# Delta-rule triangular inverse: building the per-level masked matrices on GpSimd instead of VectorE

A Trainium2 kernel in raw Bass, reviewed for correctness before it was run.

## The reference

~~~python
import math
import jax, jax.numpy as jnp
from jax import lax
import numpy as np
D_MODEL = 1024
BATCH = 1
SEQ = 256
DEPTH = 2
DEC_BATCH = 8
DEC_SEQ = 4
PAST_LEN = 1024
PAGE_SIZE = 128
N_EVEN = (DEPTH + 1) // 2
N_ODD = DEPTH // 2
H_A = 8
D_A = 64
Q_BLOCK = 128
MIX_A = H_A * D_A
H_B = 4
DK_B = 128
DV_B = 128
CONV_W = 4
DELTA_CHUNK = 64
CONV_DIM = H_B * (2 * DK_B + DV_B)
MIX_B = H_B * DV_B
MIX_EVEN = MIX_A + MIX_B
EVEN_WIDTHS = (MIX_A, MIX_A, MIX_A, H_A, CONV_DIM, H_B, H_B, MIX_B)
EVEN_PROJ = MIX_A * 3 + H_A + CONV_DIM + 2 * H_B + MIX_B
D_C = 2 * D_MODEL
H_C = 8
GD_C = D_C // H_C
CHUNK_C = 128
N_GROUPS = 4
EXPERTS_PER_GROUP = 8
N_EXPERTS = N_GROUPS * EXPERTS_PER_GROUP
TOP_K_INNER = 2
D_EXPERT = 256
EPS = 1e-6
kernel_name = 'fox_deltanet_gmlp_hmoe_step'
def rms_norm(x, w):
    xf = x.astype(jnp.float32)
    y = xf * lax.rsqrt(jnp.mean(xf * xf, axis=-1, keepdims=True) + EPS)
    return (y * w.astype(jnp.float32)).astype(x.dtype)
def layer_norm(x, w, b):
    xf = x.astype(jnp.float32)
    mu = jnp.mean(xf, axis=-1, keepdims=True)
    xc = xf - mu
    y = xc * lax.rsqrt(jnp.mean(xc * xc, axis=-1, keepdims=True) + EPS)
    return (y * w.astype(jnp.float32) + b.astype(jnp.float32)).astype(x.dtype)
def l2_normalize(x):
    return x * lax.rsqrt(jnp.sum(x * x, axis=-1, keepdims=True) + EPS)
def split_cols(z, widths):
    out, start = [], 0
    for w in widths:
        out.append(z[..., start:start + w])
        start += w
    return out
def causal_conv(xc, w):
    L = xc.shape[1] - (CONV_W - 1)
    out = xc[:, 0:L] * w[0]
    for i in range(1, CONV_W):
        out = out + xc[:, i:i + L] * w[i]
    return out
def fox_prompt(q, k, v, logf):
    n, L, H, D = q.shape
    scale = D ** -0.5
    c = jnp.swapaxes(jnp.cumsum(logf, axis=1), 1, 2)
    kpos = jnp.arange(L)
    def block(i):
        start = i * Q_BLOCK
        qb = lax.dynamic_slice_in_dim(q, start, Q_BLOCK, axis=1)
        cq = lax.dynamic_slice_in_dim(c, start, Q_BLOCK, axis=2)
        s = jnp.einsum('nqhd,nkhd->nhqk', qb, k).astype(jnp.float32) * scale
        s = s + cq[..., :, None] - c[:, :, None, :]
        qpos = start + jnp.arange(Q_BLOCK)
        s = jnp.where(kpos[None, :] <= qpos[:, None], s, -jnp.inf)
        p = jax.nn.softmax(s, axis=-1).astype(v.dtype)
        return jnp.einsum('nhqk,nkhd->nqhd', p, v)
    out = lax.map(block, jnp.arange(L // Q_BLOCK))
    return jnp.moveaxis(out, 0, 1).reshape(n, L, H, D)
def fox_sample(q, k, v, logf, k_past, v_past, logf_past):
    n, Q, H, D = q.shape
    P = k_past.shape[1]
    scale = D ** -0.5
    c_past = jnp.cumsum(logf_past.astype(jnp.float32), axis=1)
    c_new = c_past[:, -1:] + jnp.cumsum(logf, axis=1)
    cq = jnp.swapaxes(c_new, 1, 2)
    s_past = jnp.einsum('nqhd,nkhd->nhqk', q, k_past).astype(jnp.float32) * scale
    s_past = s_past + cq[..., :, None] - jnp.swapaxes(c_past, 1, 2)[:, :, None, :]
    s_new = jnp.einsum('nqhd,nkhd->nhqk', q, k).astype(jnp.float32) * scale
    s_new = s_new + cq[..., :, None] - cq[:, :, None, :]
    causal = jnp.arange(Q)[:, None] >= jnp.arange(Q)[None, :]
    s_new = jnp.where(causal, s_new, -jnp.inf)
    p = jax.nn.softmax(jnp.concatenate([s_past, s_new], axis=-1), axis=-1)
    return (jnp.einsum('nhqk,nkhd->nqhd', p[..., :P].astype(v.dtype), v_past)
            + jnp.einsum('nhqk,nkhd->nqhd', p[..., P:].astype(v.dtype), v))
def gated_delta_chunked(q, k, v, g, beta, s0):
    n, L = q.shape[0], q.shape[1]
    C = DELTA_CHUNK
    pad = (-L) % C
    nc = (L + pad) // C
    def to_chunks(a):
        a = jnp.pad(a, [(0, 0), (0, pad)] + [(0, 0)] * (a.ndim - 2))
        a = a.reshape((n, nc, C) + a.shape[2:])
        return jnp.swapaxes(jnp.moveaxis(a, 1, 0), 2, 3)
    qc, kc, vc, gch, bc = to_chunks(q), to_chunks(k), to_chunks(v), to_chunks(g), to_chunks(beta)
    gc = jnp.cumsum(gch, axis=-1)
    idx = jnp.arange(C)
    incl = idx[:, None] >= idx[None, :]
    strict = idx[:, None] > idx[None, :]
    decay = jnp.exp(jnp.where(incl, gc[..., :, None] - gc[..., None, :], -jnp.inf))
    kb = kc * bc[..., None]
    vb = vc * bc[..., None]
    a_mat = jnp.where(strict, jnp.einsum('...id,...jd->...ij', kb, kc) * decay, 0.0)
    eye = jnp.broadcast_to(jnp.eye(C, dtype=jnp.float32), a_mat.shape)
    t_mat = lax.linalg.triangular_solve(a_mat, eye, left_side=True, lower=True, unit_diagonal=True)
    w_v = jnp.einsum('...ij,...je->...ie', t_mat, vb)
    w_k = jnp.einsum('...ij,...jd->...id', t_mat, kb * jnp.exp(gc)[..., None])
    qk = jnp.where(incl, jnp.einsum('...id,...jd->...ij', qc, kc) * decay, 0.0)
    q_dec = qc * jnp.exp(gc)[..., None]
    k_dec = kc * jnp.exp(gc[..., -1:] - gc)[..., None]
    g_last = jnp.exp(gc[..., -1])
    def step(S, xs):
        w_v_c, w_k_c, qk_c, q_dec_c, k_dec_c, gl = xs
        v_new = w_v_c - jnp.einsum('nhcd,nhde->nhce', w_k_c, S)
        o = jnp.einsum('nhcd,nhde->nhce', q_dec_c, S) + jnp.einsum('nhij,nhje->nhie', qk_c, v_new)
        S = S * gl[..., None, None] + jnp.einsum('nhcd,nhce->nhde', k_dec_c, v_new)
        return S, o
    s_final, o = lax.scan(step, s0, (w_v, w_k, qk, q_dec, k_dec, g_last))
    o = jnp.moveaxis(jnp.swapaxes(o, 2, 3), 0, 1).reshape(n, nc * C, H_B, v.shape[-1])
    return o[:, :L], s_final
def even_mixer(h, conv_prefix, s0, past, w_in, w_out, f_bias, conv_w, a_log, dt_bias, o_norm_w):
    n, L, _ = h.shape
    z = jnp.einsum('nld,dc->nlc', h, w_in)
    qa, ka, va, fa, qkv_b, a_b, b_b, g_b = split_cols(z, EVEN_WIDTHS)
    q = qa.reshape(n, L, H_A, D_A)
    k = ka.reshape(n, L, H_A, D_A)
    v = va.reshape(n, L, H_A, D_A)
    logf = jax.nn.log_sigmoid(fa.astype(jnp.float32) + f_bias.astype(jnp.float32))
    if past is None:
        o_a = fox_prompt(q, k, v, logf)
    else:
        o_a = fox_sample(q, k, v, logf, *past)
    xc = jnp.concatenate([conv_prefix.astype(qkv_b.dtype), qkv_b], axis=1)
    new_conv = xc[:, L:]
    conv = jax.nn.silu(causal_conv(xc, conv_w)).astype(jnp.float32)
    qd, kd, vd = split_cols(conv, (H_B * DK_B, H_B * DK_B, H_B * DV_B))
    qd = l2_normalize(qd.reshape(n, L, H_B, DK_B)) * (DK_B ** -0.5)
    kd = l2_normalize(kd.reshape(n, L, H_B, DK_B))
    vd = vd.reshape(n, L, H_B, DV_B)
    g = -jnp.exp(a_log.astype(jnp.float32)) * jax.nn.softplus(a_b.astype(jnp.float32) + dt_bias.astype(jnp.float32))
    beta = jax.nn.sigmoid(b_b.astype(jnp.float32))
    o_b, s_new = gated_delta_chunked(qd, kd, vd, g, beta, s0.astype(jnp.float32))
    o_b = rms_norm(o_b, o_norm_w) * jax.nn.silu(g_b.astype(jnp.float32).reshape(n, L, H_B, DV_B))
    mixed = jnp.concatenate([o_a.reshape(n, L, MIX_A), o_b.reshape(n, L, MIX_B).astype(h.dtype)], axis=-1)
    out = jnp.einsum('nlc,cd->nld', mixed, w_out)
    return out, k, v, logf, s_new, new_conv
def odd_mixer(h, w_in, ln_w, ln_b, w_s, b_s, w_out):
    n, L, _ = h.shape
    z = jax.nn.gelu(jnp.einsum('nld,dc->nlc', h, w_in), approximate=False)
    u, v = z[..., :D_C], z[..., D_C:]
    v = layer_norm(v, ln_w, ln_b)
    pad = (-L) % CHUNK_C
    nc = (L + pad) // CHUNK_C
    vb = jnp.pad(v, ((0, 0), (0, pad), (0, 0))).reshape(n, nc, CHUNK_C, H_C, GD_C)
    idx = jnp.arange(CHUNK_C)
    w_m = jnp.where(idx[:, None] >= idx[None, :], w_s, 0.0).astype(v.dtype)
    mixed = jnp.einsum('hts,ncshd->ncthd', w_m, vb) + jnp.swapaxes(b_s, 0, 1)[None, None, :, :, None]
    mixed = mixed.reshape(n, nc * CHUNK_C, D_C)[:, :L]
    out = jnp.einsum('nlc,cd->nld', u * mixed, w_out)
    return out, v
def hier_moe(h, w_rg, w_re, w_gate, w_up, w_down):
    pg_logits = jnp.einsum('nld,dg->nlg', h, w_rg).astype(jnp.float32)
    pg = jax.nn.softmax(pg_logits, axis=-1)
    g_sel = jnp.argmax(pg_logits, axis=-1)
    p_sel = jnp.take_along_axis(pg, g_sel[..., None], axis=-1)[..., 0]
    le = jnp.einsum('nld,de->nle', h, w_re).astype(jnp.float32)
    le = le.reshape(le.shape[:-1] + (N_GROUPS, EXPERTS_PER_GROUP))
    le_sel = jnp.take_along_axis(le, g_sel[..., None, None], axis=2)[..., 0, :]
    top_v, top_i = lax.top_k(le_sel, TOP_K_INNER)
    weights = p_sel[..., None] * jax.nn.softmax(top_v, axis=-1)
    expert_idx = g_sel[..., None] * EXPERTS_PER_GROUP + top_i
    gates = jnp.sum(jax.nn.one_hot(expert_idx, N_EXPERTS, dtype=jnp.float32) * weights[..., None], axis=-2)
    hg = jnp.einsum('nld,edf->nlef', h, w_gate)
    hu = jnp.einsum('nld,edf->nlef', h, w_up)
    act = jax.nn.silu(hg) * hu * gates.astype(h.dtype)[..., None]
    return jnp.einsum('nlef,efd->nld', act, w_down)
def setup_inputs(seed: int = 0) -> dict:
    key = jax.random.key(seed)
    ks = jax.random.split(key, 32)
    f32 = jnp.float32
    n_pages = PAST_LEN // PAGE_SIZE
    n_used = DEC_BATCH * n_pages
    n_pool = n_used + max(1, n_used // 4)
    def nrm(k, shape, scale):
        return jax.random.normal(k, shape, f32) * scale
    x_prompt = nrm(ks[0], (BATCH, SEQ, D_MODEL), 1.0)
    x_sample = nrm(ks[1], (DEC_BATCH, DEC_SEQ, D_MODEL), 1.0)
    cache_k = nrm(ks[2], (N_EVEN, n_pool, PAGE_SIZE, H_A, D_A), 1.0)
    cache_v = nrm(ks[3], (N_EVEN, n_pool, PAGE_SIZE, H_A, D_A), 1.0)
    cache_logf = jax.nn.log_sigmoid(nrm(ks[4], (N_EVEN, n_pool, PAGE_SIZE, H_A), 1.0) + 3.0)
    state_delta = nrm(ks[5], (N_EVEN, DEC_BATCH, H_B, DK_B, DV_B), 0.1)
    state_conv = nrm(ks[6], (N_EVEN, DEC_BATCH, CONV_W - 1, CONV_DIM), 1.0)
    page_table = jax.random.permutation(ks[7], n_pool)[:n_used].reshape(DEC_BATCH, n_pages).astype(jnp.int32)
    norm_mix = 1.0 + nrm(ks[8], (DEPTH, D_MODEL), 0.02)
    norm_ffn = 1.0 + nrm(ks[9], (DEPTH, D_MODEL), 0.02)
    norm_final = 1.0 + nrm(ks[10], (D_MODEL,), 0.02)
    w_in_even = nrm(ks[11], (N_EVEN, D_MODEL, EVEN_PROJ), D_MODEL ** -0.5)
    w_out_even = nrm(ks[12], (N_EVEN, MIX_EVEN, D_MODEL), MIX_EVEN ** -0.5)
    fox_forget_bias = jax.random.uniform(ks[13], (N_EVEN, H_A), f32, minval=1.0, maxval=4.0)
    dn_conv_w = nrm(ks[14], (N_EVEN, CONV_W, CONV_DIM), CONV_W ** -0.5)
    dn_a_log = jnp.log(jax.random.uniform(ks[15], (N_EVEN, H_B), f32, minval=1.0, maxval=16.0))
    dt = jnp.exp(jax.random.uniform(ks[16], (N_EVEN, H_B), f32, minval=math.log(1e-3), maxval=math.log(1e-1)))
    dn_dt_bias = dt + jnp.log(-jnp.expm1(-dt))
    dn_norm_w = 1.0 + nrm(ks[17], (N_EVEN, DV_B), 0.02)
    w_in_odd = nrm(ks[18], (N_ODD, D_MODEL, 2 * D_C), D_MODEL ** -0.5)
    gm_ln_w = 1.0 + nrm(ks[19], (N_ODD, D_C), 0.02)
    gm_ln_b = nrm(ks[20], (N_ODD, D_C), 0.02)
    gm_spatial_w = nrm(ks[21], (N_ODD, H_C, CHUNK_C, CHUNK_C), CHUNK_C ** -0.5)
    gm_spatial_b = 1.0 + nrm(ks[22], (N_ODD, H_C, CHUNK_C), 0.02)
    w_out_odd = nrm(ks[23], (N_ODD, D_C, D_MODEL), D_C ** -0.5)
    moe_router_group = nrm(ks[24], (DEPTH, D_MODEL, N_GROUPS), D_MODEL ** -0.5)
    moe_router_expert = nrm(ks[25], (DEPTH, D_MODEL, N_EXPERTS), D_MODEL ** -0.5)
    moe_w_gate = nrm(ks[26], (DEPTH, N_EXPERTS, D_MODEL, D_EXPERT), D_MODEL ** -0.5)
    moe_w_up = nrm(ks[27], (DEPTH, N_EXPERTS, D_MODEL, D_EXPERT), D_MODEL ** -0.5)
    moe_w_down = nrm(ks[28], (DEPTH, N_EXPERTS, D_EXPERT, D_MODEL), D_EXPERT ** -0.5)
    return {'x_prompt': x_prompt, 'x_sample': x_sample, 'cache_k': cache_k, 'cache_v': cache_v,
            'cache_logf': cache_logf, 'state_delta': state_delta, 'state_conv': state_conv,
            'page_table': page_table, 'norm_mix': norm_mix, 'norm_ffn': norm_ffn, 'norm_final': norm_final,
            'w_in_even': w_in_even, 'w_out_even': w_out_even, 'fox_forget_bias': fox_forget_bias,
            'dn_conv_w': dn_conv_w, 'dn_a_log': dn_a_log, 'dn_dt_bias': dn_dt_bias, 'dn_norm_w': dn_norm_w,
            'w_in_odd': w_in_odd, 'gm_ln_w': gm_ln_w, 'gm_ln_b': gm_ln_b, 'gm_spatial_w': gm_spatial_w,
            'gm_spatial_b': gm_spatial_b, 'w_out_odd': w_out_odd, 'moe_router_group': moe_router_group,
            'moe_router_expert': moe_router_expert, 'moe_w_gate': moe_w_gate, 'moe_w_up': moe_w_up,
            'moe_w_down': moe_w_down}
def reference(x_prompt, x_sample, cache_k, cache_v, cache_logf, state_delta, state_conv, page_table,
              norm_mix, norm_ffn, norm_final, w_in_even, w_out_even, fox_forget_bias, dn_conv_w,
              dn_a_log, dn_dt_bias, dn_norm_w, w_in_odd, gm_ln_w, gm_ln_b, gm_spatial_w, gm_spatial_b,
              w_out_odd, moe_router_group, moe_router_expert, moe_w_gate, moe_w_up, moe_w_down):
    n_p = x_prompt.shape[0]
    n_s = x_sample.shape[0]
    past_len = page_table.shape[1] * cache_k.shape[2]
    xp, xs = x_prompt, x_sample
    kp, vp, lfp, sdp, scp = [], [], [], [], []
    ksm, vsm, lfs, sds, scs = [], [], [], [], []
    chunk_v = []
    for layer in range(DEPTH):
        hp = rms_norm(xp, norm_mix[layer])
        hs = rms_norm(xs, norm_mix[layer])
        if layer % 2 == 0:
            e = layer // 2
            prm = (w_in_even[e], w_out_even[e], fox_forget_bias[e], dn_conv_w[e], dn_a_log[e],
                   dn_dt_bias[e], dn_norm_w[e])
            conv0 = jnp.zeros((n_p, CONV_W - 1, CONV_DIM), xp.dtype)
            s0 = jnp.zeros((n_p, H_B, DK_B, DV_B), jnp.float32)
            mp, k1, v1, lf1, sd1, sc1 = even_mixer(hp, conv0, s0, None, *prm)
            past = (cache_k[e, page_table].reshape(n_s, past_len, H_A, D_A),
                    cache_v[e, page_table].reshape(n_s, past_len, H_A, D_A),
                    cache_logf[e, page_table].reshape(n_s, past_len, H_A))
            ms, k2, v2, lf2, sd2, sc2 = even_mixer(hs, state_conv[e], state_delta[e], past, *prm)
            kp.append(k1); vp.append(v1); lfp.append(lf1); sdp.append(sd1); scp.append(sc1)
            ksm.append(k2); vsm.append(v2); lfs.append(lf2); sds.append(sd2); scs.append(sc2)
        else:
            o = layer // 2
            prm = (w_in_odd[o], gm_ln_w[o], gm_ln_b[o], gm_spatial_w[o], gm_spatial_b[o], w_out_odd[o])
            mp, _ = odd_mixer(hp, *prm)
            ms, v_rows = odd_mixer(hs, *prm)
            chunk_v.append(v_rows)
        xp = xp + mp
        xs = xs + ms
        mprm = (moe_router_group[layer], moe_router_expert[layer], moe_w_gate[layer], moe_w_up[layer],
                moe_w_down[layer])
        xp = xp + hier_moe(rms_norm(xp, norm_ffn[layer]), *mprm)
        xs = xs + hier_moe(rms_norm(xs, norm_ffn[layer]), *mprm)
    y_prompt = rms_norm(xp, norm_final)
    y_sample = rms_norm(xs, norm_final)
    return (y_prompt, y_sample, jnp.stack(kp), jnp.stack(vp), jnp.stack(lfp), jnp.stack(sdp), jnp.stack(scp),
            jnp.stack(ksm), jnp.stack(vsm), jnp.stack(lfs), jnp.stack(sds), jnp.stack(scs), jnp.stack(chunk_v))
_drawn_inputs = setup_inputs
def setup_inputs(seed=0):
    import zlib
    import numpy as np
    out = dict(_drawn_inputs(seed))
    spreads = {}
    factors = {'norm_final': 8.526, 'gm_ln_w': 8.554, 'gm_ln_b': 8.414}
    for name, (base, spread) in spreads.items():
        noise = np.random.default_rng([zlib.crc32(name.encode()), seed]).standard_normal(out[name].shape)
        drawn = base * np.exp(spread * noise) if base else spread * noise
        out[name] = __import__('jax').numpy.asarray(drawn.astype(out[name].dtype))
    for name, factor in factors.items():
        out[name] = (out[name] * factor).astype(out[name].dtype)
    return out
~~~

## The kernel before

This version passed the check below.

Parts that the change does not touch are left out, as marked.

~~~python
from contextlib import ExitStack
import concourse.bass as bass
from concourse import mybir
F32 = mybir.dt.float32
I32 = mybir.dt.int32
ALU = mybir.AluOpType
ACT = mybir.ActivationFunctionType
AX = mybir.AxisListType
P = 128
D = 1024
KD = D // P
TP, NB, QS = 256, 8, 4
TS = NB * QS
T = TP + TS
TOK = [(0, 128), (128, 128), (256, TS)]
EPS = 1e-6
HA, DA = 8, 64
NPAIR = HA // 2
NPAGE, PG = 8, 128
HB, DB = 4, 128
CW = 4
NCT = 12
XC = (CW - 1) + TP + NB * (CW - 1 + QS)
XS = CW - 1 + TP
BIG = 1.0e30
NG, EG = 4, 8
NE = NG * EG
DE = 256
FT = DE // P
EC = 32
CS = 2 * EC
QE = P // EC
ECODE = 512
NOWHERE = 1.0e6
QC = D // 4
ROUNDS = (TP + TS) // EC
NQ = NE // QE
PC = 2 * NQ + 1
SMALL, REST = 8, 7
SLOTS = 8
MSLOTS, RSLOTS = 3 * QE, 18
UNIT = 2048
EVEN_UNITS, ODD_UNITS, MOE_UNITS = 18, 24, MSLOTS * NQ
X_TURN = 2
DC = 2048
NU = DC // P
HC = 8
SEMS = """x_loaded small_loaded rest_loaded pagetab_loaded ss_done rms_done h_ready hT_ps hT_dve hT_act
# ... lines 49 to 53 left out
 s0_loaded dl_sq dl_ss_ps dl_rms dl_qk dl_tok_ps dl_tok dl_R_ps dl_eR dl_cols_ps dl_cols dl_dt dl_dtx dl_kk_ps dl_kk
 dl_mt dl_u_ps dl_u dl_t_ps dl_t dl_scaled dl_w_ps dl_w dl_qdec   dl_s_ps dl_s
 dl_o_ps dl_o dl_osq dl_oss_ps dl_orms dl_mixed dl_vexp dl_su_ps dl_su dl_st_out
  x_new ws_loaded ws_ps ws_done   gm_v_ps gm_v gm_u_ps gm_u gm_sum gm_sq
# ... lines 58 to 63 left out
def build(nc, t):
    ctx = ExitStack()
    with ctx:
        def sb(name, shape, dt=F32):
            return ctx.enter_context(nc.sbuf_tensor(name, shape, dt))
        s = Named({n: ctx.enter_context(nc.semaphore(n)) for n in SEMS})
        s_w = [ctx.enter_context(nc.semaphore(f"w_slot{i}")) for i in range(RSLOTS)]
        s_k = [ctx.enter_context(nc.semaphore(f"k_slot{i}")) for i in range(4)]
        s_v = [ctx.enter_context(nc.semaphore(f"v_quad{i}")) for i in range(2)]
        ps = ctx.enter_context(nc.psum_tensor("ps", [P, 8, 512], F32))
# ... lines 74 to 83 left out
        negq, negT = neg2[:, 0:P], neg2[:, P:2 * P]
        lvl = sb("lvl", [P, 7, P])
        msk = sb("msk", [TS, 4, TS])
        bsel = sb("bsel", [P, NB])
# ... lines 88 to 142 left out
        A = 10692
# ... lines 144 to 164 left out
        dDT = dU
        dMT = wk(A + 1536, 3, HB, P)
        dT = wk(A + 3072, 3, HB, P)
        wqf = wk(A, HB * 2 * NB * (TS + QS))
# ... lines 169 to 171 left out
        vexp = wk(A, NB, P)
        dLT = wk(A + 4608, 3, HB, P)
        dQK = wk(A + 6144, 3, HB, P)
        dTT = wk(A + 7680, 3, HB, P)
# ... lines 176 to 179 left out
        vdt = htok[:, :, 512:1024].rearrange("p t (h e) -> p t h e", h=HB)
        vb, wkT, wv = vdt, dT, dLT
        kbe = wk(4096, 3, HB, P)
        osr = wk(4096, T)
# ... lines 184 to 199 left out
        M = (RSLOTS - SLOTS) * UNIT
# ... lines 201 to 213 left out
        nfw = ring[:, 12, 0:D]
        lvf = lvl[:, :, :].rearrange("p a b -> p (a b)")
        pl = lvf[:, 0:3 * (P + EC)].rearrange("p (t c) -> p t c", t=3)
        hot_code, hot_x = lvf[:, 480:512], lvf[:, 512:608].rearrange("p (t c) -> p t c", t=3)
# ... lines 218 to 242 left out
        WG, WU, WD = t["moe_w_gate"], t["moe_w_up"], t["moe_w_down"]
        COLS = [1544 + c * 256 for c in range(6)] + [3088, 3344] + [c * 256 for c in range(6)]
        even_src = [w_in[:, :, c:c + 256] for c in COLS] + [w_oe[:, 2 * i:2 * i + 2, :] for i in range(4)]
        odd_src = [w_io[:, :, DC + 256 * i:DC + 256 * (i + 1)] for i in range(8)] \
            + [w_io[:, :, 256 * i:256 * (i + 1)] for i in range(8)] + [w_oo[:, 2 * i:2 * i + 2, :] for i in range(8)]
        def kview(u):
            return ring[:, u % SLOTS, :].rearrange("p (k c) -> p k c", k=KD)
        def cview(u):
            return ring[:, u % SLOTS, :].rearrange("p (c d) -> p c d", c=2)
        def oslot(j):
            return j % SLOTS
        def oview(j):
            return ring[:, oslot(j), :].rearrange("p (c d) -> p c d", c=2)
        RL = MOE_UNITS // MSLOTS
        HOT_AT = MSLOTS * (X_TURN + 1)
        SEQ = [("unit", u) for u in range(HOT_AT)] + [("hot", i) for i in range(3)] + [None] \
            + [("unit", u) for u in range(HOT_AT, MOE_UNITS)]
        in_slot = [[w for p, w in enumerate(SEQ) if w and p % RSLOTS == sl] for sl in range(RSLOTS)]
        def place(what):
            sl = SEQ.index(what) % RSLOTS
            return sl, in_slot[sl].index(what)
        def moe_slot(r, u):
            return place(("unit", u))[0] if isinstance(r, int) else u % MSLOTS
        def slot_loads(sl, layer):
            own = len(in_slot[sl]) + ((ROUNDS - 1) * RL if sl < MSLOTS else 0)
            if sl >= SLOTS:
                return layer * own
            return len(range(sl, EVEN_UNITS, SLOTS)) + layer * (own + ODD_UNITS // SLOTS)
        def wait_even(eng, u):
            eng.wait_ge(s_w[u % SLOTS], 16 * (u // SLOTS + 1))
        def wait_odd(eng, j):
            eng.wait_ge(s_w[oslot(j)], 16 * (slot_loads(oslot(j), 1) - ODD_UNITS // SLOTS + j // SLOTS + 1))
        def wait_first(eng, layer, what):
            sl, i = place(what)
            eng.wait_ge(s_w[sl], 16 * (slot_loads(sl, layer) + i + 1))
        def wait_moe(eng, layer, r, u):
            if isinstance(r, int):
                wait_first(eng, layer, ("unit", u))
            else:
                sl = u % MSLOTS
                eng.wait_ge(s_w[sl], 16 * (slot_loads(sl, layer) + len(in_slot[sl]) - RL + u // MSLOTS + 1) + r * (16 * RL))
        def more(eng, layer):
            eng.wait_ge(s.flag_ready, layer + 1)
            return eng.value_load(flag[0:1, layer:layer + 1], min_val=0, max_val=1)
        SPLIT = NQ - 2
        def past(layer, r, per, n):
            return r * per + (layer * ROUNDS * per + n)
        def skip_rounds(eng):
            for sm_, per in ((s.g_ps, KD * NQ), (s.gu_ps, NQ), (s.t_ps, NQ), (s.dn_ps, NQ), (s.o_ps, 5 * NQ),
                             (s.xga, 4 * NQ), (s.xgd, 4 * NQ), (s.at_ev, NQ), (s.silu, NQ), (s.act, NQ),
                             (s.y_ev, 2 * NQ), (s.p_rdy, NQ), (s.pw_rdy, NQ), (s.xadd, 5 * NQ)):
                eng.wait_ge(sm_, per)
                eng.sem_inc(sm_, (ROUNDS - 1) * per)
            eng.wait_ge(s.p_chain, PC - 1)
            eng.sem_inc(s.p_chain, (ROUNDS - 1) * PC + 1)
        def added(layer, j):
            return layer * ROUNDS * 5 * NQ + 5 * (NQ - 1) + (1, 3, 5)[j]
        ROWS_FIRST = (2, 0, 1)
        EARLY = 3
        def x_bank(k):
            return (5, 6, 7, 0)[k % 4]
        def rms_no(n):
            return (0, 3, 4, 5, 6)[n]
        def rows_no(n):
            return (0, 3, None, 6, 9)[n]
        V_ORDER = [(0, 0), (0, 1), (1, 0), (1, 1), "s0", (2, 0), (2, 1), (3, 0), (3, 1), "s1"]
        U_ORDER = [(0, 0), (0, 1), (1, 0), (1, 1), "s0", (2, 0), (2, 1), "s1", (3, 0), (3, 1)]
        NPROJ = len(V_ORDER)
        def v_no(ev):
            return V_ORDER.index(ev) + 1
        def u_no(ev):
            return U_ORDER.index(ev) + 1
        def inv_tiles(l):
            return (0, 1, 2) if l < 2 else (0, 1)
        def inv_no(l, i):
            return 3 * min(l, 2) + 2 * max(l - 2, 0) + i + 1
        def inv_ps(i, w):
            m = TOK[i][1]
            if i < 2:
                return ps[:, 2 * w + i, :].rearrange("p (h c) -> p h c", h=HB)
            return ps[0:m, 6 + (w > 0), (w == 2) * P:(w == 2) * P + HB * m].rearrange("p (h c) -> p h c", h=HB)
        def kt_bank(n):
            return 3 + (n % 5 if n < 32 else n % 2 if n < 36 else (n - 36) % 5)
        def kt_before(n):
            return n - 5 if n < 32 or n >= 41 else n - 2 if n < 38 else -1
        HOT_BANK = (5, 6, 7, 2)
        def row_bank(k):
            return 5 + k % 3
        block = ctx.enter_context(nc.Block())
        @block.sync
        def _(sp):
            for i, (r0, n) in enumerate(TOK):
                src = t["x_prompt"][0, r0:r0 + n, :] if i < 2 else t["x_sample"].rearrange("b q d -> (b q) d")
                sp.dma_start(x[0:n, i, :], src).then_inc(s.x_loaded, 16)
            small = [
                (cwr[0:48, :], t["dn_conv_w"][0].rearrange("w (c p) -> (w c) p", p=P)),
                (scin[0:24, :], t["state_conv"][0].rearrange("b w c -> (b w) c")),
                (biasrow[:, 0:8], t["fox_forget_bias"][0:1, :].partition_broadcast(P)),
                (biasrow[:, 8:12], t["dn_dt_bias"][0:1, :].partition_broadcast(P)),
                (alog, t["dn_a_log"][0:1, :].partition_broadcast(P)),
                (onw, t["dn_norm_w"][0].rearrange("(p o) -> p o", o=1)),
            ]
            assert len(small) + 2 == SMALL
            for dst, src in small:
                sp.dma_start(dst, src).then_inc(s.small_loaded, 16)
            def load(sl, src):
                sp.dma_start(ring[:, sl, :].rearrange("p (a b) -> p a b", a=src.shape[1]) if len(src.shape) == 3
                             else ring[:, sl, :], src).then_inc(s_w[sl], 16)
            def even_used(u):
                if u < 14:
                    sp.wait_ge(s.proj_ps, 2 * (u + 1))
                elif u < 17:
                    sp.wait_ge(s.w_used, u - 13)
                else:
                    sp.wait_ge(s.gm_o_ps, 5)
            def odd_used(j):
                if j < 8:
                    sp.wait_ge(s.gm_v_ps, v_no("s0" if j < 4 else "s1"))
                elif j < 16:
                    sp.wait_ge(s.gm_u_ps, u_no("s0" if j < 12 else "s1" if j < 14 else (3, 1)))
                elif j < 23:
                    sp.wait_ge(s.w_used, 3 + j - 15)
                else:
                    sp.wait_ge(s.gm_o_ps, 10)
            def moe_load(layer, r, u):
                q, j = u // MSLOTS, u % MSLOTS
                e = QE * q + (j // 2 if j < 2 * QE else j - 2 * QE)
                w = (WG, WU, WD)[j % 2 if j < 2 * QE else 2][layer, e:e + 1]
                load(moe_slot(r, u), w.rearrange("e (p k) f -> p (e k f)", p=P))
            def first_free(layer, pos):
                old = SEQ[pos - RSLOTS] or SEQ[pos - 2 * RSLOTS]
                if old[0] == "hot":
                    sp.wait_ge(s.hot_ps, 4 * layer + (2 if old[1] < 2 else 3))
                elif old[1] % MSLOTS < 2 * QE:
                    sp.wait_ge(s.gu_ps, past(layer, 0, NQ, old[1] // MSLOTS + 1))
                else:
                    sp.wait_ge(s.dn_ps, past(layer, 0, NQ, old[1] // MSLOTS + 1))
            def round_free(layer, r, u):
                q, j = u // MSLOTS, u % MSLOTS
                if j == 0:
                    sp.wait_ge(s.gu_ps, past(layer, r, NQ, q))
                if j == 2 * QE or u == 0:
                    sp.wait_ge(s.dn_ps, past(layer, r, NQ, q))
            def first_loads(layer):
                for pos in range(RSLOTS, len(SEQ)):
                    if SEQ[pos] is None:
                        continue
                    if SEQ[pos] == ("hot", 0):
                        sp.wait_ge(s.flag_ready, layer + 1)
                        e = sp.value_load(flag[0:1, 2 + layer:3 + layer], min_val=0, max_val=NE - 1)
                    first_free(layer, pos)
# ... lines 394 to 491 left out
        consts_made = ident_made = 0
        @block.gpsimd
        def _(pool):
            nonlocal consts_made, ident_made
            n = [0]
            def ch(ins):
                n[0] += 1
                ins.then_inc(s.pool_chain, 1)
                pool.wait_ge(s.pool_chain, n[0])
            def sel(ap, pattern, base, cm, fill=0.0, op=ALU.is_ge):
                ch(nc.gpsimd.affine_select(out=ap, in_=ap, compare_op=op, fill=fill, base=base,
                                           pattern=pattern, channel_multiplier=cm))
            pool.dma_start(ptab[:, :], t["page_table"].rearrange("(o b) n -> o (b n)", o=1)).then_inc(s.pagetab_loaded, 16)
            ch(nc.gpsimd.memset(ident[:, :], 0.0))
            sel(ident[:, :], [[-1, P]], 0, 1, 1.0, ALU.not_equal)
            ident_made = n[0]
            ch(nc.gpsimd.memset(cum[:, :], 1.0))
            sel(ut, [[1, P]], 0, -1)
            ch(nc.gpsimd.memset(osel[:, :], 0.0))
            ch(nc.gpsimd.memset(osel[:, 7:8], 1.0))
            ch(nc.gpsimd.memset(negq[:, :], 0.0))
            sel(negq[:, :], [[-1, P]], 0, 1, -BIG)
            ch(nc.gpsimd.memset(negT[:, :], 0.0))
            sel(negT[:, :], [[1, P]], 0, -1, -BIG)
            ch(nc.gpsimd.memset(lvl[:, :, :], 0.0))
            for l in range(7):
                b = 1 << l
                v = lvl[:, l, :].rearrange("p (n two b) -> p n two b", two=2, b=b)[:, :, 1, :]
                ch(nc.gpsimd.memset(v, 1.0))
                sel(v, [[-2 * b, P // (2 * b)], [0, b]], 0, 1)
                sel(v, [[2 * b, P // (2 * b)], [0, b]], b - 1, -1)
            m4d = msk[:, :, :].rearrange("p m (b q) -> p m b q", q=QS)
            ch(nc.gpsimd.memset(msk[:, 0:2, :], 1.0))
            ch(nc.gpsimd.memset(msk[:, 2:4, :], 0.0))
            ch(nc.gpsimd.memset(bsel[:, :], 1.0))
            for m, fill in ((0, 0.0), (1, 0.0), (2, -BIG), (3, -BIG)):
                sel(m4d[:, m], [[-QS, NB], [0, QS]], 0, 1, fill)
                sel(m4d[:, m], [[QS, NB], [0, QS]], QS - 1, -1, fill)
            sel(utS, [[1, TS]], 0, -1)
            sel(negTS, [[1, TS]], 0, -1, -BIG)
            sel(negQS, [[-1, TS]], 0, 1, -BIG)
            for h in range(HB):
                sel(bsel[TS * h:TS * (h + 1), :], [[-QS, NB]], 0, 1)
                sel(bsel[TS * h:TS * (h + 1), :], [[QS, NB]], QS - 1, -1)
            ch(nc.gpsimd.iota(code[:, :].rearrange("p (e c) -> p e c", e=QE), pattern=[[ECODE, QE], [1, EC]], base=0,
                              channel_multiplier=0, allow_small_or_imprecise_dtypes=True))
            for j in range(QE):
                ch(nc.gpsimd.iota(pcode[EC * j:EC * (j + 1), :], pattern=[[QE * ECODE, NQ]], base=ECODE * j,
                                  channel_multiplier=1, allow_small_or_imprecise_dtypes=True))
            ch(nc.gpsimd.iota(turn_of[:, :], pattern=[[-QE * ECODE, NQ]], base=0, channel_multiplier=0,
                              allow_small_or_imprecise_dtypes=True))
            ch(nc.gpsimd.iota(esr[:, :], pattern=[[ECODE, NE]], base=-1, channel_multiplier=0,
                              allow_small_or_imprecise_dtypes=True))
            nc.gpsimd.iota(rev[:, :], pattern=[[-1, NE]], base=NE, channel_multiplier=0,
                           allow_small_or_imprecise_dtypes=True).then_inc(s.pool_chain, 1)
            n[0] += 1
            consts_made = n[0]
            pool.wait_ge(s.pagetab_loaded, 16)
            cl = t["cache_logf"][0]
            for grp in range(2):
                with pool.Fori(0, 4) as bl:
                    for pg in range(NPAGE):
                        page = pool.value_load(ptab[0:1, bass.ds(bl * NPAGE + (grp * 32 + pg), 1)], min_val=0,
                                               max_val=cl.shape[0] - 1)
                        pool.dma_start(lfp[:, grp, pg, bass.ds(bl * 8, 8)],
                                       cl[bass.ds(page, 1)].rearrange("a r h -> r (a h)")).then_inc(s.bias_pages, 16)
            pool.wait_ge(s.rest_loaded, 16 * REST)
            for l in range(2):
                nc.gpsimd.tensor_tensor(wr[:, l], wr[:, l],
                                        bc(nw[:, 2 * l + 1, :].rearrange("p (k o) -> p k o", o=1), [P, KD, NG + NE]),
                                        ALU.mult).then_inc(s.pool_chain, 1)
            cvp = t["cache_v"][0]
            pool.wait_ge(s.proj_ps, 28)
            def v_load(grp, qd):
                for bl in range(4):
                    for gi in range(4):
                        n = (4 * grp + bl) * NPAGE + 4 * qd + gi
                        page = pool.value_load(ptab[0:1, n:n + 1], min_val=0, max_val=cvp.shape[0] - 1)
                        pool.dma_start(vquad[gi:P:4, qd, bl].rearrange("p j c -> p (j c)"),
                                       cvp[bass.ds(page, 1)].rearrange("a (p j) h d -> (a p) (j h d)", j=4))\
                            .then_inc(s_v[qd], 16)
            for grp in range(2):
                for qd in range(2):
                    if grp:
                        pool.wait_ge(s.vpage_free, 16 * qd + 16)
                    v_load(grp, qd)
            pool.wait_ge(s.dl_t_ps, inv_no(6, 1))
            nc.gpsimd.memset(wqf, 0.0).then_inc(s.pool_chain, 1)
        @block.tensor
        def _(pe):
            mm = nc.tensor.matmul
            tr = nc.tensor.transpose
            def hT_copied(n, k):
                pe.wait_ge((s.hT_dve, s.hT_act)[k % 2], 4 * n + k // 2 + 1)
            def transpose_k(n, k, tiles=ROWS_FIRST):
                if k >= 4:
                    hT_copied(n, k - 4)
                for i in tiles:
                    r0, m = TOK[i]
                    last = tr(ps[:, x_bank(k), r0:r0 + m], x[0:m, i, k::KD], ident[0:m, 0:m])
                if 1 in tiles:
                    last.then_inc(s.hT_ps, 1)
            def transpose_tile(src, j, late=()):
                for k in range(KD):
                    for jj in range(j + 1) if j == 2 and k in late else (j,):
                        if j < 2 and k in late:
                            continue
                        i = ROWS_FIRST[jj]
                        r0, m = TOK[i]
                        last = tr(ps[:, k, r0:r0 + m], src[0:m, i, k::KD], ident[0:m, 0:m])
                    if j == 2:
                        last.then_inc(s.hT_ps, 1)
            def spin(bank, n):
                for _ in range(n):
                    mm(ps[:, bank, 0:2 * P], ident[:, :], cum[:, 0:2 * P], start=True, stop=True)
            def out_proj(j, c):
                if c == 0:
                    wait_even(pe, 14 + j)
                w = cview(14 + j)
                for i in range(2):
                    for hf in range(2):
                        mm(ps[:, 2 * i + hf, :], mixT[:, 2 * j + c, P * i:P * (i + 1)],
                           w[:, c, 512 * hf:512 * (hf + 1)],
                           start=(j == 0 and c == 0), stop=(j == 3 and c == 1))
                for qr in range(4):
                    last = mm(ps[TS * qr:TS * (qr + 1), 4, 0:QC], mixT[:, 2 * j + c, TP:T],
                              w[:, c, QC * qr:QC * (qr + 1)],
                              start=(j == 0 and c == 0), stop=(j == 3 and c == 1))
                if c == 1:
                    last.then_inc(s.w_used, 1)
            def out_last(lhs, w, c0, stop_sem):
                for e in range(2):
                    for qr in range(4):
                        last = mm(ps[TS * qr:TS * (qr + 1), 4, 0:QC], lhs[:, c0 + e, TP:T],
                                  w[:, e, QC * qr:QC * (qr + 1)], start=False, stop=e == 1)
                last.then_inc(stop_sem, 1)
                for b in range(4):
                    for e in range(2):
                        last = mm(ps[:, b, :], lhs[:, c0 + e, P * (b // 2):P * (b // 2 + 1)],
                                  w[:, e, 512 * (b % 2):512 * (b % 2 + 1)], start=False, stop=e == 1)
                    last.then_inc(stop_sem, 1)
            pe.wait_ge(s.pool_chain, ident_made)
            for _ in range(20):
                mm(ps[:, 0, 0:P], ident[:, :], ident[:, :], start=True, stop=True)
            for j in range(3):
                pe.wait_ge(s.h_ready, j + 1)
                transpose_tile(htok, j)
            def small():
                pe.wait_ge(s.pool_chain, consts_made)
                pe.wait_ge(s.small_loaded, 16 * SMALL)
                for i, (r0, m) in enumerate(TOK):
                    for k in range(KD):
                        last = mm(ps[0:m, 4, 16 * i:16 * i + 16], hT[:, k, r0:r0 + m], wsm[:, k, :],
                                  start=k == 0, stop=k == KD - 1)
                last.then_inc(s.first_ps, 1)
                tr(ps[:, 6, 0:48], cwr[0:48, :], ident[0:48, 0:48]).then_inc(s.first_ps, 1)
                for c in range(NCT):
                    last = tr(ps[:, 5, 24 * c:24 * (c + 1)], scin[0:24, P * c:P * (c + 1)], ident[0:24, 0:24])
                last.then_inc(s.first_ps, 1)
            for c in range(28):
                if c % 2 == 0:
# ... lines 653 to 877 left out
            for l in range(7):
                for i in inv_tiles(l):
                    pe.wait_ge(s.dl_mt, inv_no(l, i))
                    pe.wait_ge(s.dl_t, 1 + (2 * inv_no(l - 1, i) if l else 0))
                    u = inv_ps(i, 0)
                    m = TOK[i][1]
                    for h in range(HB):
                        last = mm(u[:, h, :], dMT[0:m, i, h, 0:m], dT[0:m, i, h, 0:m], start=True, stop=True)
                    last.then_inc(s.dl_u_ps, 1)
                for i in inv_tiles(l):
                    m = TOK[i][1]
                    pe.wait_ge(s.dl_u, inv_no(l, i))
                    for h in range(HB):
                        if l < 6:
# ... lines 892 to 896 left out
            pe.wait_ge(s.dl_scaled, 2)
            pe.wait_ge(s.dl_t, 3 + 2 * inv_no(5, 1))
            for i, (r0, m) in enumerate(TOK):
                for h in range(HB):
# ... lines 901 to 1310 left out
        def _(act):
            n = [0]
            A_ = nc.scalar.activation
# ... lines 1314 to 1626 left out
        def _(dve):
            V = nc.vector
# ... lines 1629 to 1690 left out
            W_ = XC - 3
# ... lines 1692 to 1765 left out
                    dve.wait_ge(s.kpage_free, m // 4)
                V.tensor_copy(kpT[:, m % 4].rearrange("p c (b a) -> p c a b", b=4),
                              ps[:, kt_bank(m), :].rearrange("p (c a b) -> p c a b", c=NPAIR, b=4)).then_inc(s.kt_dve, 1)
            def delta_rows(j):
                i, (r0, m) = j // 2, TOK[j // 2]
                dve.wait_ge(s.dl_tok_ps, j + 1)
                V.tensor_copy((ktok if j % 2 == 0 else vtok)[0:m, i, :], ps[0:m, (3, 4, 3, 4, 0, 1)[j], :]).then_inc(s.dl_tok, 1)
            dve.wait_ge(s.out_misc, 16 * 11)
            for grp in range(2):
                for m in range(36 * grp + 1, 32 * grp + 32, 2):
                    k_tile(m)
                dve.wait_ge(s.sa_s_ps, grp + 1)
                V.tensor_reduce(pmax[:, 16 + grp:17 + grp], ps[:, 0:3, :].rearrange("p a b -> p (a b)")[:, 0:1056],
                                AX.X, ALU.max, negate=True).then_inc(s.sa_max, 1)
                if grp == 0:
                    k_tile(33)
                else:
                    delta_rows(0)
                    delta_rows(1)
                dve.wait_ge(s.sa_exp, 3 * grp + 3)
                ch(V.tensor_reduce(psm[:, 16 + grp:17 + grp], psx[:, 3 * grp:3 * grp + 3], AX.X, ALU.add))
                ch(V.reciprocal(pinv[:, 16 + grp:17 + grp], psm[:, 16 + grp:17 + grp]))
                if grp == 0:
                    k_tile(35)
                else:
                    delta_rows(2)
                    delta_rows(3)
                dve.wait_ge(s.sa_o_ps, 2 * grp + 1)
                V.tensor_scalar(sO, ps[:, 7, :], pinv[:, 16 + grp:17 + grp], None, ALU.mult).then_inc(s.sa_o, 1)
                if grp:
                    delta_rows(4)
                dve.wait_ge(s.sa_o_ps, 2 * grp + 2)
                for e in range(2):
                    dst = mixT[64 * e:64 * e + 64, 0:NPAIR, TP + 16 * grp:TP + 16 * grp + 16]\
                        .rearrange("p c (b q) -> p c b q", b=4)
                    for c in range(NPAIR):
                        src = ps[64 * e:64 * e + 64, 5, P * c:P * (c + 1)].rearrange("p (b j) -> p b j", b=4)
                        last = V.tensor_copy(dst[:, c], src[:, :, 8 * c + 4 * e:8 * c + 4 * e + 4])
                    last.then_inc(s.sa_o, 1)
            delta_rows(5)
            dve.wait_ge(s.dl_cols_ps, 1)
            for i in range(3):
                m = TOK[i][1]
                ch(V.tensor_copy(gcc[0:m, i, :], ps[0:m, 6, 4 * i:4 * i + 4]))
                last = V.tensor_tensor(kdc[0:m, i, :], ps[0:m, 6, 16 + 4 * i:20 + 4 * i], gcc[0:m, i, :], ALU.subtract)
            last.then_inc(s.dl_cols, 1)
            dve.wait_ge(s.dl_eR, 3)
            for i in range(3):
                m = TOK[i][1]
                for h in range(HB):
                    V.scalar_tensor_tensor(dDT[0:m, i, h, 0:m], ps[0:m, 3 + i, P * h:P * h + m], gcc[0:m, i, h:h + 1],
                                           negT[:, :] if i < 2 else negTS, ALU.subtract, ALU.add,
                                           ).then_inc(s.dl_dt, 1)
            dve.wait_ge(s.dl_cols, 2)
            V.tensor_tensor(bex, beta, egc, ALU.mult).then_inc(s.dl_scaled, 1)
            for i in range(3):
                m = TOK[i][1]
                dve.wait_ge(s.dl_kk_ps, i + 1)
                dve.wait_ge(s.dl_dtx, i + 1)
                for w, dst in ((0, dLT), (1, dQK)):
                    src = ps[0:m, w, :].rearrange("p (h c) -> p h c", h=HB)[:, :, 0:m]
                    if i == 2 and w:
                        for h in range(HB):
                            last = V.tensor_tensor(dq4[TS * h:TS * (h + 1), :], src[:, h, :], dDT[0:m, i, h, 0:m], ALU.mult)
                        last.then_inc(s.dl_kk, 1)
                    else:
                        V.tensor_tensor(dst[0:m, i, :, 0:m], src, dDT[0:m, i, :, 0:m], ALU.mult).then_inc(s.dl_kk, 1)
            dve.wait_ge(s.dl_kk, 6)
            idb = bc(ident[:, :].rearrange("p (o c) -> p o c", o=1), [P, HB, P])
            for i in range(3):
                ch(V.tensor_copy(dT[:, i], idb))
                last = V.tensor_copy(dTT[:, i], idb)
            last.then_inc(s.dl_t, 1)
            dve.wait_ge(s.dl_t, 1)
            def inv_m(l):
                for i in inv_tiles(l):
                    m = TOK[i][1]
                    V.tensor_tensor(dMT[0:m, i, :, 0:m], dLT[0:m, i, :, 0:m],
                                    bc(lvl[0:m, l, 0:m].rearrange("p (o c) -> p o c", o=1), [m, HB, m]),
                                    ALU.mult).then_inc(s.dl_mt, 1)
            inv_m(0)
            for l in range(7):
                for i in inv_tiles(l):
                    m = TOK[i][1]
                    dve.wait_ge(s.dl_u_ps, inv_no(l, i))
                    V.tensor_tensor(dU[0:m, i, :, 0:m], inv_ps(i, 0),
                                    bc(beta[0:m, i, :].rearrange("p (h o) -> p h o", o=1), [m, HB, m]),
                                    ALU.mult).then_inc(s.dl_u, 1)
                if l < 6:
                    inv_m(l + 1)
                for i in inv_tiles(l):
                    m = TOK[i][1]
                    dve.wait_ge(s.dl_t_ps, inv_no(l, i))
                    if l < 6:
                        V.tensor_tensor(dT[0:m, i, :, 0:m], dT[0:m, i, :, 0:m], inv_ps(i, 1), ALU.subtract)\
                            .then_inc(s.dl_t, 1)
                    V.tensor_tensor(dTT[0:m, i, :, 0:m], dTT[0:m, i, :, 0:m], inv_ps(i, 2), ALU.subtract)\
                        .then_inc(s.dl_t, 1)
            dve.wait_ge(s.dl_t, 3 + 2 * inv_no(5, 1))
            for i in range(2):
                V.tensor_tensor(cv[:, 0:HB, P * i:P * (i + 1)], cv[:, 0:HB, P * i:P * (i + 1)], eR[:, i], ALU.mult)
            dve.wait_ge(s.pool_chain, consts_made + 3)
            V.tensor_tensor(wqd[:, :, 1, :, 0:QS], cv[:, 0:HB, TP:T].rearrange("p h (b q) -> p h b q", q=QS),
                            eR[:, 2, :, 0:TS].rearrange("p h (b q) -> p h b q", q=QS), ALU.mult).then_inc(s.dl_qdec, 1)
            hv = lambda b: ps[:, b, :].rearrange("p (h c) -> p h c", h=HB)
            for i in range(3):
                m = TOK[i][1]
                dve.wait_ge(s.dl_w_ps, i + 1)
                V.tensor_copy(wv[0:m, i], hv(2 * i)[0:m]).then_inc(s.dl_w, 1)
            dve.wait_ge(s.dl_s_ps, 1)
            V.tensor_copy(Sp[:, 0], hv(2)).then_inc(s.dl_s, 1)
            dve.wait_ge(s.dl_s_ps, 2)
            for h in range(HB):
                last = V.tensor_tensor(v4[TS * h:TS * (h + 1), :], wv[0:TS, 2, h, :], ps[TS * h:TS * (h + 1), 5, 0:P],
                                       ALU.subtract)
            last.then_inc(s.dl_s, 1)
            dve.wait_ge(s.dl_s_ps, 3)
            V.tensor_tensor(wv[:, 1], wv[:, 1], hv(3), ALU.subtract).then_inc(s.dl_s, 1)
            ch(V.tensor_tensor(Sp[:, 1], Sp[:, 0], bc(eR[:, 1, :, P - 1:P], [P, HB, P]), ALU.mult))
            dve.wait_ge(s.dl_s_ps, 4)
            V.tensor_tensor(Sp[:, 1], Sp[:, 1], hv(2), ALU.add).then_inc(s.dl_st_out, 1)
            dve.wait_ge(s.dl_s, 2)
            for b in range(NB):
                V.tensor_scalar(vexp[:, b, :], v4, bsel[:, b:b + 1], None, ALU.mult).then_inc(s.dl_vexp, 1)
            S04 = S0.rearrange("p (b h) e -> p b h e", h=HB)
            for h in range(HB):
                last = V.tensor_tensor(S04[:, :, h, :], S04[:, :, h, :],
                                       bc(eR[:, 2, h, QS - 1:TS:QS].rearrange("p (b o) -> p b o", o=1), [P, NB, P]),
                                       ALU.mult)
            ch(last)
            dve.wait_ge(s.dl_o, HB)
            V.scalar_tensor_tensor(gT, oT, onw, gT, ALU.mult, ALU.mult)
            dve.wait_ge(s.dl_orms, 1)
            V.reciprocal(osr[0:8, :], osr[0:8, :]).then_inc(s.dl_orms, 1)
            dve.wait_ge(s.dl_orms, 2)
            for h in range(HB):
                dve.wait_ge(s.dl_oss_ps, 2 + h)
                V.tensor_tensor(mixT[:, 4 + h, :], gT[:, h, :], ps[:, (5, 6, 7, 5)[h], 0:T], ALU.mult).then_inc(s.dl_mixed, 1)
            for j in range(8):
                q, h = j // HB, j % HB
                dve.wait_ge(s.dl_su_ps, j + 1)
                V.tensor_tensor(S04[:, 4 * q:4 * q + 4, h, :], S04[:, 4 * q:4 * q + 4, h, :],
                                ps[:, 6 + j % 2, :].rearrange("p (b e) -> p b e", b=4), ALU.add).then_inc(s.dl_su, 1)
            def add_out(n):
                dve.wait_ge(s.gm_o_ps, 5 * n + 1)
                for qr in range(4):
                    xs = x[0:TS, 2, QC * qr:QC * (qr + 1)]
                    last = V.tensor_tensor(xs, xs, ps[TS * qr:TS * (qr + 1), 4, 0:QC], ALU.add)
                last.then_inc(s.x_new, 1)
                for b in range(4):
                    dve.wait_ge(s.gm_o_ps, 5 * n + b + 2)
                    xs = x[:, b // 2, 512 * (b % 2):512 * (b % 2 + 1)]
                    last = V.tensor_tensor(xs, xs, ps[:, b, :], ALU.add)
                    if b % 2:
                        last.then_inc(s.x_new, 1)
            add_out(0)
            def first_of(dst, eq, width, base):
                rv = bc(rev[:, NE - width:NE].rearrange("p (o c) -> p o c", o=1), [P, 3, width])
                ch(V.tensor_tensor(eq, eq, rv, ALU.mult))
                ch(V.tensor_reduce(mr, eq, AX.X, ALU.max))
                ch(V.tensor_tensor(dst, eq, bc(mr, [P, 3, width]), ALU.is_equal))
            def moe(layer, n_):
                hT_even(n_)
                inverse(n_, 1, 0, 3)
# ... lines 1930 to 2202 left out
OUTS = [("y_prompt", (1, TP, D)), ("y_sample", (NB, QS, D)), ("k_prompt", (1, 1, TP, HA, DA)),
# ... lines 2204 to 2207 left out
def kernel(**inputs):
# ... lines 2209 to 2213 left out
    for name, value in inputs.items():
        a = np.ascontiguousarray(value)
        arrays[f"in_{name}"] = a
        t[name] = nc.dram_tensor(f"in_{name}", a.shape, mybir.dt.from_np(a.dtype), kind="ExternalInput").ap()
    for name, shape in OUTS:
        t[name] = nc.dram_tensor(f"out_{name}", shape, F32, kind="ExternalOutput").ap()
# ... lines 2220 to 2223 left out
~~~

## The change

The blockwise inverse of the delta-rule matrix runs seven levels, and each level needs `dMT`, which is `dLT` multiplied by that level's 0/1 mask. This version keeps level 0 on VectorE and moves levels 1 to 6 to GpSimd, which is otherwise idle there. A tile's mask product starts as soon as TensorE has finished reading that tile's previous `dMT`. VectorE is then left with only the PSUM work on the critical chain.

~~~diff
--- before.py
+++ after.py
@@ -315,8 +315,10 @@
         def inv_tiles(l):
             return (0, 1, 2) if l < 2 else (0, 1)
         def inv_no(l, i):
             return 3 * min(l, 2) + 2 * max(l - 2, 0) + i + 1
+        def level_mask(l, m):
+            return bc(lvl[0:m, l, 0:m].rearrange("p (o c) -> p o c", o=1), [m, HB, m])
         def inv_ps(i, w):
             m = TOK[i][1]
             if i < 2:
                 return ps[:, 2 * w + i, :].rearrange("p (h c) -> p h c", h=HB)
@@ -574,8 +576,14 @@
                 for qd in range(2):
                     if grp:
                         pool.wait_ge(s.vpage_free, 16 * qd + 16)
                     v_load(grp, qd)
+            for l in range(1, 7):
+                for i in inv_tiles(l):
+                    m = TOK[i][1]
+                    pool.wait_ge(s.dl_u_ps, inv_no(l - 1, i))
+                    nc.gpsimd.tensor_tensor(dMT[0:m, i, :, 0:m], dLT[0:m, i, :, 0:m], level_mask(l, m),
+                                            ALU.mult).then_inc(s.dl_mt, 1)
             pool.wait_ge(s.dl_t_ps, inv_no(6, 1))
             nc.gpsimd.memset(wqf, 0.0).then_inc(s.pool_chain, 1)
         @block.tensor
         def _(pe):
@@ -1836,24 +1844,18 @@
                 ch(V.tensor_copy(dT[:, i], idb))
                 last = V.tensor_copy(dTT[:, i], idb)
             last.then_inc(s.dl_t, 1)
             dve.wait_ge(s.dl_t, 1)
-            def inv_m(l):
-                for i in inv_tiles(l):
-                    m = TOK[i][1]
-                    V.tensor_tensor(dMT[0:m, i, :, 0:m], dLT[0:m, i, :, 0:m],
-                                    bc(lvl[0:m, l, 0:m].rearrange("p (o c) -> p o c", o=1), [m, HB, m]),
-                                    ALU.mult).then_inc(s.dl_mt, 1)
-            inv_m(0)
+            for i in range(3):
+                m = TOK[i][1]
+                V.tensor_tensor(dMT[0:m, i, :, 0:m], dLT[0:m, i, :, 0:m], level_mask(0, m), ALU.mult).then_inc(s.dl_mt, 1)
             for l in range(7):
                 for i in inv_tiles(l):
                     m = TOK[i][1]
                     dve.wait_ge(s.dl_u_ps, inv_no(l, i))
                     V.tensor_tensor(dU[0:m, i, :, 0:m], inv_ps(i, 0),
                                     bc(beta[0:m, i, :].rearrange("p (h o) -> p h o", o=1), [m, HB, m]),
                                     ALU.mult).then_inc(s.dl_u, 1)
-                if l < 6:
-                    inv_m(l + 1)
                 for i in inv_tiles(l):
                     m = TOK[i][1]
                     dve.wait_ge(s.dl_t_ps, inv_no(l, i))
                     if l < 6:
~~~

## The check

The check is the build for the chip, then a run in the instruction-level simulator with its race detector on. The run must end, and the outputs must be finite and agree with the reference within bounds. The ways it can end:

A. it passes
B. a data race: two accesses to the same memory (SBUF, PSUM or DRAM) that nothing orders, a PSUM bank conflict among them
C. a semaphore race: a wait that different increments can meet, or an increment or clear that is not ordered with a wait and can change what the wait sees
D. deadlock or hang: instructions wait on each other for ever, whether the build finds the cycle, the simulator stops, or the run times out
E. NaN or inf turns up in an output or on the way
F. wrong values: finite, but they differ from the reference by more than the check allows
G. a read of memory that was never written or still holds another tile's data, or an access out of bounds
H. the build refuses the kernel: no space, an operand or instruction that the hardware rules do not allow, or a check of the builder such as low-precision accumulation
I. the chip stops the program with an error

## The review, before the run

**`dl_mt`: producers and waits.** This is the riskiest place, because the semaphore now has two producers. VectorE increments it three times at level 0, once per tile. GpSimd increments it 3 + 2·5 = 13 times for levels 1 to 6. The total is 16, and `inv_no(6, 1)` = 3·2 + 2·4 + 1 + 1 = 16, so the totals agree and nothing starves.

The partial waits are the problem. TensorE executes `pe.wait_ge(s.dl_mt, inv_no(l, i))`, so at level 0 it waits for 1, then 2, then 3. Call VectorE's increments D0, D1, D2 and GpSimd's first P10.
- P10 is gated only by `pool.wait_ge(s.dl_u_ps, inv_no(l - 1, i))` with l = 1, i = 0, which is `dl_u_ps >= 1`.
- TensorE raises `dl_u_ps` to 1 after the level-0 products of tile 0, and those needed only D0.
- So P10 is ordered after D0, but nothing orders it after D1 or D2.

TensorE's wait for 2 can therefore be met by {D0, D1} or by {D0, P10}. In the second case TensorE would read `dMT[:, 1]` before VectorE has written it. The wait for 3 has the same ambiguity. GpSimd's tile 1 needs `dl_u_ps >= 2`, which proves only that the ambiguous wait passed.

Before the change all 16 increments came from one in-order engine, so the count identified the tile. Now it does not.

**Would timing hide it?** Probably, as far as values go. VectorE issues its three level-0 products back to back with no wait between them, the two large ones at roughly 0.6 to 0.7 µs each. P10 comes after four matmuls and then a 512-element two-input GpSimd operation costing over 1 µs. D1 and D2 very likely land first, and the numbers come out right. That is elapsed time and not an ordering edge, and the race detector is on. No other edge helps, since GpSimd waits on nothing from VectorE at this point.

**`dMT` reuse (WAR).** Each GpSimd write waits for the previous level's `dl_u_ps` of the same tile, which TensorE raises after reading it. For l = 2 the waits are 4 and 5; for l = 3 they are 7 and 8. The indices are right, and level 1 correctly includes tile 2.

**`dLT` reads.** VectorE waits `dl_kk >= 6` before level 0, and D0, TensorE and `dl_u_ps` carry that to GpSimd. Safe. The later overwrite through `wv = dLT` follows `dl_w_ps`, after TensorE has consumed the level-6 mask product. Safe.

**`lvl`.** GpSimd built it under `pool_chain`, each step waited. The `lvf` views are used later, in the MoE part. Safe.

**`wqf` memset.** It covers A to A + 2304 and overlaps `dMT` from A + 1536. The wait `dl_t_ps >= inv_no(6, 1)` follows the last `dl_mt`, so GpSimd's own earlier writes are complete. Safe.

**`pool_chain`.** The new instructions increment `dl_mt`, so `consts_made + 3` still counts two `wr` products and the memset. Safe.

**Deadlock.** GpSimd reaches the loop after the page loads, whose `vpage_free` waits depend on the earlier attention work. Then P(l) needs U(l−1), and U(l) needs P(l). No cycle.

**Legality and numerics.** All operands are SBUF fp32; the Trainium skill's GPSIMD page bars only PSUM, which is not touched. Broadcast `tensor_tensor` on GpSimd is already used for `wr`. Multiplying by a 0/1 mask is exact. `level_mask` is the old expression unchanged.

**Least trusted place:** the first GpSimd increment of `dl_mt` against VectorE's second and third. A separate semaphore for GpSimd's products, or holding its first product until `dl_u_ps >= 3`, would close it.

Chances: A 13%, B 7%, C 74%, D 1%, E 1%, F 1%, G 1%, H 1%, I 1%.

Forecast: C.

## The result

The version failed with a semaphore race.

~~~text
SemaphoreRace: Pool (I-3337) increments semaphore 160:dl_mt from 3 to 4 and is not ordered after PE (I-4823)'s wait for it >= 2, which can be met by DVE (I-12801) (incremented it to 2) and also by this update: on hardware the wait may pass after either.
~~~

## The repair

A later version passed the same check. Against the failing version:

~~~diff
--- before.py
+++ after.py
@@ -879,19 +879,22 @@
                     for h in range(HB):
                         last = mm(ps[0:m, w, P * h:P * h + m], cv[:, 4 + h, r0:r0 + m],
                                   cv[:, (4 if w == 0 else 0) + h, r0:r0 + m], start=True, stop=True)
                 last.then_inc(s.dl_kk_ps, 1)
             pe.wait_ge(s.dl_kk, 6)
             pe.wait_ge(s.dl_eR, 3)
             pe.wait_ge(s.dl_dt, 12)
             for l in range(7):
                 for i in inv_tiles(l):
-                    pe.wait_ge(s.dl_mt, inv_no(l, i))
+                    if l:
+                        pe.wait_ge(s.dl_mt, inv_no(l, i) - 3)
+                    else:
+                        pe.wait_ge(s.dl_kk, 7 + i)
                     pe.wait_ge(s.dl_t, 1 + (2 * inv_no(l - 1, i) if l else 0))
                     u = inv_ps(i, 0)
                     m = TOK[i][1]
                     for h in range(HB):
                         last = mm(u[:, h, :], dMT[0:m, i, h, 0:m], dT[0:m, i, h, 0:m], start=True, stop=True)
                     last.then_inc(s.dl_u_ps, 1)
                 for i in inv_tiles(l):
                     m = TOK[i][1]
                     pe.wait_ge(s.dl_u, inv_no(l, i))
@@ -1841,19 +1844,19 @@
             dve.wait_ge(s.dl_kk, 6)
             idb = bc(ident[:, :].rearrange("p (o c) -> p o c", o=1), [P, HB, P])
             for i in range(3):
                 ch(V.tensor_copy(dT[:, i], idb))
                 last = V.tensor_copy(dTT[:, i], idb)
             last.then_inc(s.dl_t, 1)
             dve.wait_ge(s.dl_t, 1)
             for i in range(3):
                 m = TOK[i][1]
-                V.tensor_tensor(dMT[0:m, i, :, 0:m], dLT[0:m, i, :, 0:m], level_mask(0, m), ALU.mult).then_inc(s.dl_mt, 1)
+                V.tensor_tensor(dMT[0:m, i, :, 0:m], dLT[0:m, i, :, 0:m], level_mask(0, m), ALU.mult).then_inc(s.dl_kk, 1)
             for l in range(7):
                 for i in inv_tiles(l):
                     m = TOK[i][1]
                     dve.wait_ge(s.dl_u_ps, inv_no(l, i))
                     V.tensor_tensor(dU[0:m, i, :, 0:m], inv_ps(i, 0),
                                     bc(beta[0:m, i, :].rearrange("p (h o) -> p h o", o=1), [m, HB, m]),
                                     ALU.mult).then_inc(s.dl_u, 1)
                 for i in inv_tiles(l):
                     m = TOK[i][1]
~~~

## Which parts matter

Each of these was run through the same check:

- only the part of the repair at lines 888 to 888 (from `pe.wait_ge(s.dl_mt, inv_no(l, i))`) of the failing version: deadlocked ("DeadlockException: Deadlock detected! / simulate(): machine quiescent with 31 timeline(s) still parked — deadlock: /   core 0 I-1017: parked on SemWait { wait: SyncWait { sync_type: semaphore, id: 115, ant_name: Some("w_used"), wait_mode: sem_ge_imm, wait_value: Some(1), wait_reg: None }, receive_overhead_ns: 0 }")
- only the part of the repair at lines 1850 to 1850 (from `V.tensor_tensor(dMT[0:m, i, :, 0:m], dLT[0:m, i, :, 0:m], level_mask(0`) of the failing version: deadlocked ("DeadlockException: Deadlock detected! / simulate(): machine quiescent with 31 timeline(s) still parked — deadlock: /   core 0 I-1017: parked on SemWait { wait: SyncWait { sync_type: semaphore, id: 115, ant_name: Some("w_used"), wait_mode: sem_ge_imm, wait_value: Some(1), wait_reg: None }, receive_overhead_ns: 0 }")

## Why

The fault is that one counting semaphore, `dl_mt`, now has two producers, while its consumer still tells tiles apart by count alone.

On VectorE, the level-0 loop ends in `level_mask(0, m), ALU.mult).then_inc(s.dl_mt, 1)` and runs three times: D0, D1, D2. On GpSimd, the new loop over levels 1 to 6 ends in `ALU.mult).then_inc(s.dl_mt, 1)` and runs 3 + 5·2 = 13 times. TensorE waits with `pe.wait_ge(s.dl_mt, inv_no(l, i))`.

`inv_no(0, 1)` is 0 + 0 + 1 + 1 = 2, and no other pair gives 2, so the wait for >= 2 in the message is level 0, tile 1. GpSimd's first product, l = 1 and i = 0, is held only by `pool.wait_ge(s.dl_u_ps, inv_no(l - 1, i))`, which is `dl_u_ps` >= 1. TensorE raises that value with `last.then_inc(s.dl_u_ps, 1)` after tile 0, before it reaches the wait for 2.

GpSimd's first increment is therefore ordered after D0. It is not ordered after D1, after D2, or after TensorE's wait for 2. That wait can be met by D0 and D1, or by D0 and the GpSimd increment.

In the run, the flagged increment took the semaphore from 3 to 4. That fits D0, D1 and D2 all landing first, with this as GpSimd's first increment. The timing was benign, but the checker asks for an order and there is none. The wait for 3 has the same gap by the same reasoning, although the message names only the wait for 2.

The repair gives each producer its own semaphore:
- Level 0 on VectorE now increments `dl_kk`. The six increments printed for it also come from VectorE, so the level-0 products become counts 7, 8 and 9. TensorE waits `pe.wait_ge(s.dl_kk, 7 + i)`.
- `dl_mt` is now incremented only by GpSimd, from 1 to 13. TensorE waits `inv_no(l, i) - 3`, which is 1 at l = 1, i = 0 and 16 − 3 = 13 at l = 6, i = 1.

Each count again names one product, because each semaphore is advanced by one engine in program order. This is a cure and not a way to quiet the checker: the level-0 read now depends on the very write it needs.

Both parts of the repair are needed, as the partial runs show.

With only the TensorE part, VectorE still puts level 0 on `dl_mt`, so `dl_kk` stops at 6. TensorE stands at its first wait, for `dl_kk` >= 7, and no printed line is left to supply the seventh increment. GpSimd and VectorE both wait for `dl_u_ps` >= 1, which TensorE raises only after that wait.

With only the VectorE part, TensorE at l = 0, i = 0 first waits for `dl_mt` >= 1 and raises `dl_u_ps` afterwards. GpSimd first waits for `dl_u_ps` >= 1 and raises `dl_mt` afterwards. Each waits for the other's later line.

Both deadlock messages show a wait on `w_used` >= 1. It fits `sp.wait_ge(s.w_used, u - 13)` at u = 14, a load waiting on TensorE progress, and so probably a consequence and not the cause. The `out_proj` calls that raise `w_used` are in lines left out, so that link is not pinned down.

A smaller repair would hold GpSimd's first product until `dl_u_ps` >= 3 (not run). By then TensorE has passed its waits for 1, 2 and 3. The cost is some overlap at level 1.

## On a chip

It could: the engines run unsynchronised, so if GpSimd's first increment landed before VectorE's second, TensorE could read `dMT` for tile 1 before it was fully written and the inverse could be silently wrong. That rests on the tool message ("on hardware the wait may pass after either") and on the Trainium skill's architecture overview, which calls unsynchronised access to the same memory a real hazard. The code's timing makes that order unlikely, and nothing shown measures how often it would occur.

## The review in hindsight

The review chose C and named the cause. The deciding step was to label the increments and ask what gates GpSimd's first one: "P10 is gated only by `pool.wait_ge(s.dl_u_ps, inv_no(l - 1, i))` with l = 1, i = 0, which is `dl_u_ps >= 1`." From there it found that the wait for 2 can be met by {D0, D1} or {D0, P10}, which is the pair of meanings the message reports.

Two further steps held up. It did not stop when the totals agreed at 16, and it separated timing from order: "That is elapsed time and not an ordering edge". The run bears this out, since the flagged increment came at 3 to 4 and the detector still refused it.

Its first proposed fix, a separate semaphore for GpSimd's products, has the same shape as the repair that passed. Its second, holding the first product until `dl_u_ps >= 3`, was not run. No real flaw was found.

## What to carry to other kernels

When part of a loop's work moves to another engine, check every semaphore the moved instructions increment. If the old engine still increments the same one, a count may no longer say which product is ready, even when the totals match. For each consumer wait, list the increments that could reach that value and find what keeps the second engine's increments from standing in for those that the wait counts, such as an edge that keeps them after the wait; being slower is not such an edge. Splitting the semaphore by producer worked here, but the increments and the waits must move together: in the runs above, either half alone deadlocked.
